# A change to a kernel

A Trainium2 kernel in raw Bass for eight cores. Each change is traced through the code before it is run; then its result is given, and at the end why.

## The inputs

From the reference program:

~~~python
D_MODEL = 1024
BATCH = 2
SEQ = 16384
DEPTH = 2
DEC_BATCH = 8
DEC_SEQ = 16
PAST_LEN = 1024
CHUNK = 64
WINDOW = 128
N_WIN_CHUNKS = WINDOW // CHUNK
HEAD_DIM = 64
N_Q_HEADS = 8
N_KV_HEADS = 2
GROUP = N_Q_HEADS // N_KV_HEADS
ATTN_WIDTH = N_Q_HEADS * HEAD_DIM
KV_WIDTH = N_KV_HEADS * HEAD_DIM
POOL_WINDOWS = (2, 4, 8, 16)
N_POOL_GROUPS = 4
POOL_WIDTH = 512
POOL_GROUP_DIM = POOL_WIDTH // N_POOL_GROUPS
POOL_MAXW = max(POOL_WINDOWS)
POOL_HIST = POOL_MAXW - 1
N_BRANCHES = 2
IN_WIDTH = ATTN_WIDTH + 2 * KV_WIDTH + POOL_WIDTH + N_BRANCHES * D_MODEL
D_FF = 2816
CONV_WIDTH = 3
CONV_HIST = CONV_WIDTH - 1
EPS = 1e-6
NEG_INF = -1e30
kernel_name = "hybrid_streaming_swa_pool_convffn_step"
def setup_inputs(seed: int = 0) -> dict:
    key = jax.random.key(seed)
    ks = jax.random.split(key, 24)
    def nrm(k, shape, scale):
        return jax.random.normal(k, shape, jnp.float32) * scale
    return {
        'x_prompt': nrm(ks[0], (BATCH, SEQ, D_MODEL), 1.0),
        'x_sample': nrm(ks[1], (DEC_BATCH, DEC_SEQ, D_MODEL), 1.0),
        'cache_k': nrm(ks[2], (DEPTH, DEC_BATCH, WINDOW, N_KV_HEADS, HEAD_DIM), 1.0),
        'cache_v': nrm(ks[3], (DEPTH, DEC_BATCH, WINDOW, N_KV_HEADS, HEAD_DIM), 1.0),
        'state_pool': nrm(ks[4], (DEPTH, DEC_BATCH, POOL_HIST, POOL_WIDTH), 1.0),
        'state_conv': nrm(ks[5], (DEPTH, DEC_BATCH, CONV_HIST, 2 * D_FF), 1.0),
        'norm_mix': 1.0 + nrm(ks[6], (DEPTH, D_MODEL), 0.05),
        'w_in': nrm(ks[7], (DEPTH, D_MODEL, IN_WIDTH), D_MODEL ** -0.5),
        'q_norm': 1.0 + nrm(ks[8], (DEPTH, HEAD_DIM), 0.05),
        'k_norm': 1.0 + nrm(ks[9], (DEPTH, HEAD_DIM), 0.05),
        'sinks': nrm(ks[10], (DEPTH, N_Q_HEADS), 1.0),
        'w_pool': nrm(ks[11], (DEPTH, N_POOL_GROUPS, POOL_GROUP_DIM, POOL_GROUP_DIM), POOL_GROUP_DIM ** -0.5),
        'pool_scale': 1.0 + nrm(ks[12], (DEPTH, POOL_WIDTH), 0.05),
        'w_br_attn': nrm(ks[13], (DEPTH, ATTN_WIDTH, D_MODEL), ATTN_WIDTH ** -0.5),
        'w_br_pool': nrm(ks[14], (DEPTH, POOL_WIDTH, D_MODEL), POOL_WIDTH ** -0.5),
        'gate_bias': nrm(ks[15], (DEPTH, N_BRANCHES, D_MODEL), 0.01),
        'w_out': nrm(ks[16], (DEPTH, D_MODEL, D_MODEL), D_MODEL ** -0.5),
        'norm_ffn': 1.0 + nrm(ks[17], (DEPTH, D_MODEL), 0.05),
        'w_up': nrm(ks[18], (DEPTH, D_MODEL, 2 * D_FF), D_MODEL ** -0.5),
        'conv_w': nrm(ks[19], (DEPTH, CONV_WIDTH, 2 * D_FF), CONV_WIDTH ** -0.5),
        'conv_b': nrm(ks[20], (DEPTH, 2 * D_FF), 0.01),
        'w_down': nrm(ks[21], (DEPTH, D_FF, D_MODEL), D_FF ** -0.5),
    }
~~~

## The kernel

This version passes the check below. Parts that the changes do not touch are left out, as marked.

~~~python
from contextlib import ExitStack
import numpy as np
import concourse.bass as bass
import concourse.mybir as mybir
from concourse.bass_utils import run_bass_kernel_spmd
F32 = mybir.dt.float32
BF16 = mybir.dt.bfloat16
ACTF = mybir.ActivationFunctionType
ALU = mybir.AluOpType
NCORES = 8
D = 1024
KT = 8
OWN = 4096
HALO = 384
TS = 16
TP = HALO + OWN
TT = TP + TS
EPS = 1e-6
DFF = 2816
NCH = 44
NJ = 22
PVL = 222
NXS = 4
NFG = 9
FW = 480
N0 = HALO + TS
NE = 194 + TS
MIX_UNITS = [("kv", 2048), ("q", 4096), ("pin", 4096), ("eg0", 4096), ("eg1", 4096), ("eg2", 4096), ("eg3", 4096),
             ("bra", 4096), ("brp", 4096), ("out0", 4096), ("out1", 4096)]
FFN_UNITS = [(f"up{f}", 4096) for f in range(11)] + [(f"dn{u}", 4096 if u < 5 else 2048) for u in range(6)]
UNITS = MIX_UNITS + FFN_UNITS
SIZE = dict(UNITS)
NU = len(UNITS)
UIDX = {n: i for i, (n, _) in enumerate(UNITS)}
OFF_G = [0, 8]
OFF_GB = 16
OFF_PS = 32
OFF_CW = [36, 80, 124]
OFF_CB = 168
OFF_GQ = 212
OFF_GK = 213
OFF_SK = 214
class Banks:
    def __init__(self, n=8):
        self.n = n
        self.clock = 0
        self.rel = {b: b - n for b in range(n)}
        self.busy = set()
        self.old = {}
    def get(self):
        b = min((b for b in range(self.n) if b not in self.busy), key=lambda x: self.rel[x])
        self.busy.add(b)
        return b
    def pair(self):
        c = [b for b in range(0, self.n, 2) if b not in self.busy and b + 1 not in self.busy]
        if not c:
            c = [b for b in range(self.n - 1) if b not in self.busy and b + 1 not in self.busy]
        b = min(c, key=lambda x: max(self.rel[x], self.rel[x + 1]))
        self.busy |= {b, b + 1}
        return b
    def put(self, *bs):
        for b in bs:
            self.clock += 1
            self.busy.discard(b)
            self.rel[b] = self.clock
# ... lines 66 to 76 left out
    g.N, g.PE, g.samp = N0, HALO, HALO
# ... lines 78 to 81 left out
    g.tiles = [0, 128, 256]
# ... lines 83 to 88 left out
        g.N = g.PE = 384 if l == 1 and i == 1 else 512
        g.C0, g.lead0, g.samp = 0, 0, None
        g.nsegs = g.rsegs = [(0, g.N, t)]
        g.tiles = list(range(0, g.N, 128))
# ... lines 93 to 107 left out
        g.samp = i == 0
# ... lines 109 to 123 left out
    def __init__(self):
        self.n = 0
        self.ends = {}
    def take(self, ended_by, slot=None):
        if slot is None:
            slot = self.n % NXS
            self.n += 1
        prev = self.ends.get(slot)
        self.ends[slot] = (f"xs{slot}", ended_by) if ended_by[0] == "st" else ("dve_xn", ended_by)
        return slot, prev
def order_of_work(mg, fg, nm):
    sl = Slots()
    out = []
    add = out.append
    ncast = [0]
    def cast():
        if ncast[0] < len(CASTS):
            add(("cast", ncast[0]))
            ncast[0] += 1
    def load(J, p, slot=None):
        J.slot[p], prev = sl.take((J.k, 2 * p + 1), slot)
        add(("load", J, p, prev))
    def rload(g, p, slot=None):
        g.slot[p], prev = sl.take(("st", g.k, p), slot)
        add(("rload", g, p, prev))
    def loads(J):
        for p in range(4):
            load(J, p)
    def scales(J):
        add(("root", J))
        for p in range(4):
            add(("scale", J, p))
    def projections(G, pooled=True):
        parts = [[("qk", G, "k"), ("sq", G, "k")]]
        for j in range(4):
            parts.append(([("pin", G, 3 - j), ("win", G, 3 - j)] if pooled else []) + [("qk", G, j), ("rms", G, "k" if j == 0 else j - 1), ("sq", G, j)]
                         + ([("dT", G, 4 - j)] if pooled and j else []))
        vs = list(range(len(G.tiles))) + (["s"] if G.samp else [])
        parts.append([("v", G, t) for t in vs[:2]])
        parts.append([("rms", G, 3)] + [("v", G, t) for t in vs[2:]] + ([("dT", G, 0)] if pooled else [])
                     + ([("pins", G)] if G.samp else []) + [("state", G)])
        return parts
    def att(G):
        n = len(G.att)
        steps = [[] for _ in range(2 * n + 1)]
        for a in range(n):
            steps[2 * a].append(("S", G, a))
            steps[2 * a + 1].append(("PV", G, a))
            steps[2 * a + 2].insert(0, ("T", G, a))
        return steps
    def att_close(*Gs):
        A = [(G, a) for G in Gs for a in range(len(G.att))]
        steps = []
        for i in range(len(A) + 2):
            steps.append(([("T",) + A[i - 2]] if 0 <= i - 2 < len(A) else []) + ([("PV",) + A[i - 1]] if 0 <= i - 1 < len(A) else [])
                         + ([("S",) + A[i]] if i < len(A) else []))
        return steps
    def mixer(l, i, steps):
        G, last = mg[l][i], i == 8
        job = nm[l, "f", 0] if last else nm[l, "m", i + 2] if 1 <= i <= 6 else None
        steps = list(steps)
        if last:
            for n in ("up0", "up1", "up2"):
                add(("wload", l, n))
        if job is not None:
            loads(job)
        for m in range(KT):
            add(("E", G, m))
            if steps:
                out.extend(steps.pop(0))
            if m in (1, 3, 5) and 1 <= i <= 7:
                cast()
            if job is not None:
                if 1 <= m <= 4:
                    add(("stat", job, m - 1))
                if m == 5:
                    add(("fold2", job))
                if m == 6:
                    add(("fold3", job))
            if last and m in (1, 3, 5):
                add(("wload", l, f"up{(m + 5) // 2}"))
                add(("wload", l, f"up{(m + 11) // 2}"))
        if last:
            add(("wload", l, "up9"))
            add(("wload", l, "up10"))
        if job is not None:
            scales(job)
        for p in range(4):
            rload(G, p)
        add(("F", G, 0, 0))
        while steps:
            out.extend(steps.pop(0))
        add(("F", G, 0, 1))
        for c in range(4):
            add(("Fx", G, c))
        add(("F", G, 1, 0))
        for c in range(4, 8):
            add(("Fx", G, c))
    def ffn_up(l, g, mid):
        for j in range(NJ):
            add(("up", g, j, 0))
            add(("up", g, j, 1))
            if j > 0:
                add(("gelu", g, j - 1))
            mid(j)
        add(("gelu", g, NJ - 1))
        if g.last or g.samp:
            add(("cstate", g))
# ... lines 232 to 247 left out
    def head():
        G0, G1, G2 = mg[0][0:3]
        n0, n1, n2 = (nm[0, "m", i] for i in range(3))
        for p in range(4):
            add(("x2k", n0, p))
        scales(n0)
        out.extend([("qk", G0, "k"), ("sq", G0, "k")])
        out.extend([("v", G0, t) for t in (0, 1, 2, "s")])
        add(("rms", G0, "k"))
        for p in range(4):
            add(("x2k", n1, p))
        scales(n1)
        add(("xe", G0))
        out.extend([("qk", G1, "k"), ("sq", G1, "k"), ("v", G1, 0), ("v", G1, 1), ("rms", G1, "k"), ("v", G1, 2), ("v", G1, 3)])
        for p in range(4):
            load(n2, p)
        for j in (3, 2, 1, 0):
            out.extend([("pin", G0, j), ("win", G0, j)])
        for j in (3, 2, 1):
            add(("pin", G1, j))
        for p in range(4):
            add(("stat", n2, p))
            add(("dT", G0, 3 - p))
        add(("pins", G0))
        add(("state", G0))
        for j in range(4):
            out.extend([("qk", G0, j), ("rms", G0, j - 1) if j else ("wpt", 0), ("sq", G0, j)])
        add(("rms", G0, 3))
        add(("fold2", n2))
        steps = att_close(G0)
        for j in range(4):
            out.extend([("qk", G1, j)] + ([("rms", G1, j - 1)] if j else []) + [("sq", G1, j)])
            if j == 0:
                add(("fold3", n2))
            if j in (1, 3):
                out.extend(steps.pop(0))
            add(("win", G1, 3 - j))
            add(("dT", G1, 3 - j))
            if j == 2:
                add(("pin", G1, 0))
                scales(n2)
        add(("rms", G1, 3))
        out.extend([("qk", G2, "k"), ("sq", G2, "k")])
        for j in range(4):
            out.extend([("pin", G2, 3 - j), ("win", G2, 3 - j), ("qk", G2, j), ("rms", G2, "k" if j == 0 else j - 1), ("sq", G2, j)])
            if j:
                add(("dT", G2, 4 - j))
            if steps:
                out.extend(steps.pop(0))
        out.extend([("v", G2, 0), ("v", G2, 1), ("rms", G2, 3), ("v", G2, 2), ("v", G2, 3), ("dT", G2, 0)])
        for g in range(4):
            add(("fold", 0, g))
    def change():
        g = fg[0][8]
        G0, G1, G2 = mg[1][0:3]
        n0, n1, n2 = (nm[1, "m", i] for i in range(3))
# ... lines 304 to 338 left out
        load(n2, 3, 3)
        for c in range(4):
            add(("dnx", g, c))
        for p in projections(G0):
            out.extend(p)
        add(("xe", G0))
        for p in range(4):
            if p < 3:
                add(("pin", G1, 3 - p))
            add(("stat", n2, p))
        add(("wpt", 1))
        steps = att_close(G0, G1)
# ... lines 351 to 373 left out
        for f in range(4):
            add(("fold", 1, f))
    for l in range(2):
        if l == 0:
            head()
        for i in range(9):
            steps = []
            if i < 8 and (i > 0 or l == 0):
                steps = att(mg[l][i + 1])
            mixer(l, i, steps)
            if 1 <= i <= 6:
                for p in projections(mg[l][i + 2]):
# ... lines 386 to 409 left out
CASTS = [(0, n) for n, _ in FFN_UNITS] + [(1, n) for n, _ in UNITS]
BASE = 16512
END = 229344
def build(marks, final):
    nc = bass.Bass("TRN2", target_bir_lowering=False)
    def din(name, shape, dt=F32):
        return nc.dram_tensor(name, list(shape), dt, kind="ExternalInput").ap()
    def dout(name, shape, dt=F32):
        return nc.dram_tensor(name, list(shape), dt, kind="ExternalOutput").ap()
# ... lines 419 to 443 left out
    xm = [nc.dram_tensor(f"xm{l}", [KT, 128, TT], F32, kind="Internal").ap() for l in range(2)]
    x1 = nc.dram_tensor("x1", [KT, 128, TT], F32, kind="Internal").ap()
    wb = nc.dram_tensor("wb", [2 * NU, 128, 4096], BF16, kind="Internal").ap()
    with ExitStack() as es:
        off = {}
        def tile(name, shape, dt, at_):
            n = (int(np.prod(shape[1:])) * (4 if dt == F32 else 2) + 31) // 32 * 32
            off[name] = (at_, at_ + n)
            assert at_ + n <= END, name
            return nc.alloc_sbuf_tensor_at(name, list(shape), dt, offset=at_)
        top = [BASE]
        def sb(name, shape, dt):
            t = tile(name, shape, dt, top[0])
            top[0] = off[name][1]
            return t
# ... lines 459 to 474 left out
        nhl = sb("nhl", [128, 2, 512], BF16)
        sqx = [sb(f"sqx{i}", [128, 512], F32) for i in range(3)]
# ... lines 477 to 479 left out
        def mixw(n):
            wt[n] = sb("w_" + n, [128, SIZE[n]], BF16)
# ... lines 482 to 488 left out
        PT = [sb(f"PT{i}", [128, 2, 1024], BF16) for i in range(2)]
        pinb = [sb(f"pinb{i}", [128, 528], F32) for i in range(3)]
        win = [sb(f"win{i}", [128, 528], F32) for i in range(2)]
# ... lines 492 to 494 left out
        wpt = sb("wpt_s", [128, 512], BF16)
# ... lines 496 to 526 left out
        M = off["mixT"][0]
        onesf = tile("onesf", [128, 128], F32, off["aT0"][0])
        srt = [tile(f"srt{i}", [128, 512], F32, off[f"tg0{i}"][0]) for i in range(2)]
        sq = [tile(f"sq{i}", [128, 512], BF16, off[f"tg1{i}"][0]) for i in range(2)]
# ... lines 531 to 546 left out
        psb = es.enter_context(nc.psum_tensor("psb", [128, 8, 512], F32))
        def pvc(l, o, n=1):
            return pv[:, l * PVL + o: l * PVL + o + n]
        def wv(n, k):
            return wt[n][:, 0:SIZE[n]].rearrange("p (k c) -> p k c", k=k)
        mg = [mixer_groups(l) for l in range(2)]
        fg = [ffn_groups(l) for l in range(2)]
        xn, aT, dT = [xn0, xn1], [aT0, aT1], [dT0, dT1]
# ... lines 555 to 586 left out
        for l in range(2):
            for g in mg[l]:
                J = nm[l, "m", g.i] = Norm()
# ... lines 590 to 592 left out
            for g in fg[l]:
                J = nm[l, "f", g.i] = Norm()
# ... lines 595 to 597 left out
        for (l, kind, i), J in nm.items():
            J.src = ("xT" if l == 0 else "x1") if kind == "m" else f"xm{l}"
            J.A, J.B = min(s[0] for s in J.segs), max(s[1] for s in J.segs)
            J.slot = {}
        AG = order_of_work(mg, fg, nm)
        dram = {"xT": xT, "x1": x1, "xm0": xm[0], "xm1": xm[1]}
        def stored_by(src, t, n):
            if src == "xT":
                return []
            gs, segs = (mg[int(src[2])], "rsegs") if src[1] == "m" else (fg[0], "osegs")
            return [g for g in gs for (a, b, u) in (g.rsegs if segs == "rsegs" else g.osegs) if u < t + n and t < u + b - a]
        def rows(x, p, t, n):
            return x[2 * p:2 * p + 2, :, t:t + n].rearrange("k p t -> p k t")
        sems, value, bank = {}, {}, {}
        def sem(name):
            if name not in sems:
                sems[name] = es.enter_context(nc.semaphore(name))
            return sems[name]
        def up(name, key, n=1):
            value[name] = value.get(name, 0) + n
            marks[name, key] = value[name]
            return sem(name), n
        def at(name, key):
            assert not final or (name, key) in marks, (name, key)
            return sem(name), marks.get((name, key), 0)
        sq_turn = {it[1:]: i for i, it in enumerate([it for it in AG if it[0] == "sq"])}
        sq_at = list(sq_turn)
# ... lines 625 to 630 left out
        def span_of(G, c):
            return 0 if c == "k" else G.C0
        def flat(G):
            return G.i < 3
        PB = Banks()
        def pe(e):
            def take(key, *ended):
                b = PB.get()
                bank[key] = b
                old = PB.old.get(b)
                PB.old[b] = ended
                return b, old
            e.wait_ge(*at("dve_const", 0))
            for it in AG:
                k, G = it[0], it[1]
                if k == "x2k":
# ... lines 647 to 652 left out
                    for h in range(2):
                        kk = 2 * p + h
                        e.wait_ge(*at("dve_x2" if h else "act_x2", (J.k, kk)))
                        e.matmul(out=psb[:, b, J.A:J.B], lhsT=onesf[:, :], rhs=sqx[kk % 3][:, J.A:J.B],
                                 start=kk == 0, stop=kk == 7).then_inc(*up("pe_x2", (J.k, kk)))
                elif k == "root" and G.keep is None:
# ... lines 659 to 662 left out
                    e.matmul(out=psb[:, b, G.A:G.B], lhsT=ones[:, :], rhs=nhl[:, 0, G.A:G.B],
                             start=True, stop=True).then_inc(*up("pe_norm", G.k))
                elif k == "scale" and it[2] == 3:
                    PB.put(bank["n", G.k])
                elif k == "qk":
# ... lines 668 to 672 left out
                        e.wait_ge(*at(*old))
                    if G.first and c in ("k", 0):
                        e.wait_ge(*at(f"w{G.l}_{n}", G.l))
                    for kk in range(KT):
                        if c == "k":
                            e.wait_ge(*at("dve_xn", (G.k, kk)))
                        ins = e.matmul(out=psb[:, b, a:G.N], lhsT=w[:, kk, col:col + 128], rhs=G.X[:, kk, a:G.N],
                                       start=kk == 0, stop=kk == KT - 1)
                    ins.then_inc(*up("pe_qk", (G.k, c)))
                elif k == "rms":
# ... lines 683 to 688 left out
                    e.matmul(out=psb[:, b, a:G.N], lhsT=bones[:, :], rhs=sq[s][:, a:G.N],
                             start=True, stop=True).then_inc(*up("pe_rms", (G.k, c)))
                    PB.put(b)
                    PB.put(bank["qk", G.k, c])
# ... lines 693 to 704 left out
                elif k == "pin":
# ... lines 706 to 714 left out
                    for kk in range(KT):
                        ins = e.matmul(out=psb[:, b, a:G.N], lhsT=w[:, kk, j * 128:(j + 1) * 128], rhs=G.X[:, kk, a:G.N],
                                       start=kk == 0, stop=kk == KT - 1)
                    ins.then_inc(*up("pe_pin", (G.k, j)))
                    if flat(G):
                        PB.put(b)
# ... lines 721 to 743 left out
                elif k == "PV":
# ... lines 745 to 753 left out
                    if a == 0:
                        e.wait_ge(*at("dve_v", (G.k, "s" if G.samp else len(G.tiles) - 1)))
                        if G.i < 2:
                            e.wait_ge(*at("pool_ones", G.l))
# ... lines 758 to 795 left out
                elif k == "E":
# ... lines 797 to 814 left out
                    for a in (1, 0):
# ... lines 816 to 826 left out
                        if m == 0 and a == 0:
                            e.wait_ge(*at("dve_aT", (G.k, len(G.att) - 1)))
                            if G.i == 0:
                                e.wait_ge(*at(f"w{G.l}_bra", G.l))
# ... lines 831 to 893 left out
        def act(e):
# ... lines 895 to 901 left out
            for it in AG:
                k, G = it[0], it[1]
                if k == "x2k":
# ... lines 905 to 911 left out
                    e.activation(out=sqx[kk % 3][:, J.A:J.B], in_=xst[J.keep][:, kk, J.A:J.B],
                                 func=ACTF.Square).then_inc(*up("act_x2", (J.k, kk)))
                    before = ("pe_x2", (J.k, 7))
                elif k == "stat":
                    J, p = it[1:]
                    s = J.slot[p]
                    if p == 0:
                        e.wait_ge(*at(*before))
                    before = ("pool_hl", (J.k, "sub"))
                    e.wait_ge(*at(f"xs{s}", ("ld", J.k, p)))
                    if J.zero is not None:
                        e.wait_ge(*at("pool_zero", (J.k, p)))
                    for h in range(2):
                        kk = 2 * p + h
                        if kk >= 3:
                            e.wait_ge(*at("pool_x2", (J.k, kk - 2)))
                        b = 0 if kk == 0 else 1 + kk % 2
                        e.activation(out=sqx[b][:, J.A:J.B], in_=xs[s][:, h, J.A:J.B],
                                     func=ACTF.Square).then_inc(*up("act_x2", (J.k, kk)))
                elif k == "fold2":
                    e.wait_ge(*at("pool_x2", (G.k, 7)))
                    for h in range(2):
                        e.activation(out=sqx[1][64 - h * 64:128 - h * 64, G.A:G.B], in_=sqx[0][h * 64:64 + h * 64, G.A:G.B],
                                     func=ACTF.Copy).then_inc(*up("act_fold", (G.k, h)))
                elif k == "fold3":
                    e.wait_ge(*at("pool_hl", (G.k, "sub")))
                    e.activation(out=nhl[0:64, 0, G.A:G.B], in_=nhl[0:64, 1, G.A:G.B],
                                 func=ACTF.Copy).then_inc(*up("act_hl", G.k))
                elif k == "root":
                    o = psb[:, bank["n", G.k], G.A:G.B]
                    if G.keep is None:
                        e.wait_ge(*at("pe_norm", G.k))
                    else:
                        e.wait_ge(*at("pe_x2", (G.k, 7)))
# ... lines 946 to 948 left out
                elif k == "sq":
                    c = it[2]
                    a, n = span_of(G, c), sq_turn[G, c]
                    if c == "k" and G.i >= 3:
                        e.wait_ge(*at("dve_mix", (mg[G.l][G.i - 2].k, 7)))
                    if G.l == 1 and G.first and c == "k":
                        e.wait_ge(*at("pool_mul", ("0f8", NJ - 3)))
                        e.wait_ge(*at("dve_mul", ("0f8", NJ - 1)))
                    e.wait_ge(*at("pe_qk", (G.k, c)))
                    e.activation(out=sq[n % 2][:, a:G.N], in_=psb[:, bank["qk", G.k, c], a:G.N],
                                 func=ACTF.Square).then_inc(*up("act_sq", (G.k, c)))
                elif k == "rms":
                    c = it[2]
                    a, n = span_of(G, c), sq_turn[G, c]
                    if n >= 2:
                        e.wait_ge(*at("dve_qk", (sq_at[n - 2][0].k, sq_at[n - 2][1])))
                    e.wait_ge(*at("pe_rms", (G.k, c)))
                    r = srt[n % 2][:, a:G.N]
                    e.activation(out=r, in_=psb[:, bank["rms", G.k, c], a:G.N], func=ACTF.Ln, bias=epst[:, 0:1],
# ... lines 968 to 970 left out
                elif k == "pin":
# ... lines 972 to 974 left out
                    if n >= 3:
                        P, pj = pin_at[n - 3]
                        e.wait_ge(*at("dve_dT", (P.k, pj)))
                        e.wait_ge(*at("pool_ph", (P.k, pj)))
                    e.wait_ge(*at("pe_pin", (G.k, j)))
                    if G.own:
                        e.activation(out=pb[:, 16:16 + G.N], in_=psb[:, b, 0:G.N], func=ACTF.Copy).then_inc(*up("act_pin", (G.k, j)))
# ... lines 982 to 1005 left out
                elif k == "E":
# ... lines 1007 to 1010 left out
                    if m == 0 and G.i + 1 < 9:
                        e.wait_ge(*at("dve_qk", (mg[G.l][max(2, G.i + 1)].k, 3)))
                    if n >= 2:
                        P, pm = mix_at[n - 2]
# ... lines 1015 to 1042 left out
                elif k == "wload":
                    l, n = it[1:]
                    i = l * NU + UIDX[n]
                    if n == "up0":
                        e.wait_ge(*at("pe_out", (mg[l][7].k, 7)))
                        e.wait_ge(*at("dve_res", (mg[l][7].k, 7)))
                        e.wait_ge(*at("pool_ph", (mg[l][8].k, 0)))
                        for st in ("st_kp", "st_ph", "st_kn", "st_pss"):
                            e.wait_ge(*at(st, l))
                        e.wait_ge(*at("st_o32", (mg[l][8].k, 3)))
                    elif n == "up9":
                        e.wait_ge(*at("dve_mix", (mg[l][8].k, 7)))
                    elif n == "dn0":
                        e.wait_ge(*at("pe_out", (mg[l][8].k, 7)))
                    elif n in ("kv", "q", "pin"):
                        e.wait_ge(*at("pe_up", ("0f8", {"kv": 1, "q": 3, "pin": 5}[n], 1)))
                    elif n == "eg0":
                        e.wait_ge(*at("dve_xn", (mg[1][2].k, 3)))
                    elif n == "brp":
                        e.wait_ge(*at("pe_dn", ("0f8", 7)))
# ... lines 1063 to 1067 left out
                    e.wait_ge(*at("dve_dn", (G.k, m)))
                    e.dma_start(out=yT_o[m, :, G.t0 - HALO:G.t0 - HALO + G.n], in_=xs[G.slot[p]][:, 1, 0:G.n]).then_inc(
                        *up("y_act", m, 16))
        def dve(e):
            e.memset(onesf[:], 1.0 / D)
            e.memset(epst[:], EPS)
            e.memset(ones[:], 1.0 / D)
# ... lines 1075 to 1079 left out
            for it in AG:
                k, G = it[0], it[1]
                if k == "x2k":
# ... lines 1083 to 1089 left out
                    x = xst[J.keep][:, kk, J.A:J.B]
                    e.tensor_tensor(out=sqx[kk % 3][:, J.A:J.B], in0=x, in1=x, op=ALU.mult).then_inc(*up("dve_x2", (J.k, kk)))
                elif k == "scale":
                    J, p = it[1:]
                    if p == 0:
                        if J.k == "1m1":
                            e.wait_ge(*at("pe_up", ("0f8", 7, 1)))
                        if J.lead0:
                            e.memset(J.dst[:, :, 0:J.lead0], 0.0)
                        e.wait_ge(*at("act_root", J.k))
                    X, o = (xs[J.slot[p]], 0) if J.keep is None else (xst[J.keep], 2 * p)
                    for h in range(2):
                        kk = 2 * p + h
                        e.scalar_tensor_tensor(out=J.dst[:, kk, J.A:J.B], in0=X[:, o + h, J.A:J.B], scalar=pvc(J.l, OFF_G[J.ni] + kk),
                                               in1=psb[:, bank["n", J.k], J.A:J.B], op0=ALU.mult, op1=ALU.mult).then_inc(
                            *up("dve_xn", (J.k, kk)))
                elif k == "xe":
                    e.wait_ge(*at("dve_xn", (G.k, 7)))
                    e.tensor_copy(out=xE[:, :, 0:G.N - G.C0], in_=G.X[:, :, G.C0:G.N]).then_inc(*up("dve_xe", G.k))
                elif k == "rms":
                    c = it[2]
                    r, b = srt[sq_turn[G, c] % 2], bank["qk", G.k, c]
                    if c == "k" and G.i >= 3:
                        P = mg[G.l][G.i - 1]
                        e.wait_ge(*at("pe_s", (P.k, len(P.att) - 1, 1)))
                    if c == "k" and G.l == 1 and (G.samp or G.last):
                        e.wait_ge(*at("st_kn" if G.samp else "st_kp", 0))
# ... lines 1117 to 1127 left out
                elif k == "v":
# ... lines 1129 to 1131 left out
                    if t == 0 and G.i >= 3:
                        P = mg[G.l][G.i - 1]
                        e.wait_ge(*at("pe_pv", (P.k, len(P.att) - 1)))
                    if t == "s" or (G.last and t == 3):
                        if (G.l, t) != (0, "s"):
                            e.wait_ge(*at("st_o32", (G0_.k, "s") if G.l == 0 else (GL.k, 3) if t == "s" else (mg[1][0].k, "s")))
                        e.wait_ge(*at("pe_v", (G.k, t)))
                        e.tensor_copy(out=o32[0:n, :], in_=src)
# ... lines 1140 to 1208 left out
                elif k == "PV":
                    a = it[2]
                    n, pi, b = G.att[a][1], att_turn[G, a] % 2, bank["pv", G.k, a]
                    O = psb[0:n, b:b + 2, 0:260].rearrange("p g (h e) -> p g h e", h=4)
# ... lines 1213 to 1224 left out
                elif k == "T":
# ... lines 1226 to 1228 left out
                    e.wait_ge(*at("pe_t", (G.k, a)))
                    e.tensor_copy(out=G.eA[:, :, col - G.off:col - G.off + n], in_=o[:, 0:4, 0:n]).then_inc(*up("dve_aT", (G.k, a)))
                elif k == "fold":
                    l, f = it[1:]
# ... lines 1233 to 1257 left out
                elif k == "up":
# ... lines 1259 to 1261 left out
                    b = bank["up", G.k, j, h]
                    e.wait_ge(*at("act_st" if G.last or G.samp else "act_ev", (G.k, j, h)))
                    e.scalar_tensor_tensor(out=u, in0=psb[:, b, 1:1 + G.NN], scalar=pvc(G.l, OFF_CW[1] + c), in1=u,
                                           op0=ALU.mult, op1=ALU.add).then_inc(*up("dve_tap1", (G.k, j, h)))
# ... lines 1266 to 1299 left out
        for (G, j) in pin_at:
            win_first[G, j] = 1 - z
            z = win_last[G, j] = (1 - z + j) % 2
        def first_load(e, n, parts=1):
            h = SIZE[n] // parts
            for i in range(parts):
                e.dma_start(out=wt[n][:, i * h:(i + 1) * h], in_=wun[UIDX[n], :, i * h:(i + 1) * h]).then_inc(*up("w0_" + n, 0, 16))
        def pool(e):
# ... lines 1308 to 1316 left out
            first_load(e, "pin", 2)
            e.wait_ge(*at("xs1", ("ld", mg[0][2].k, 1)))
            first_load(e, "q", 2)
            e.dma_start(out=ident[:], in_=ident_d).then_inc(*up("c_ident", 0, 16))
            e.dma_start(out=kcache[:], in_=ckT_d[0]).then_inc(*up("kcache", 0, 16))
            e.dma_start(out=Vcache[:, :, 0:64], in_=cv_d[0]).then_inc(*up("Vcache", 0, 16))
            for n in ("brp", "eg0", "bra", "eg1", "eg2", "eg3"):
                first_load(e, n)
            e.wait_ge(*at("dve_xn", (mg[0][1].k, 7)))
            first_load(e, "out0")
            for it in AG:
# ... lines 1328 to 1330 left out
                    if prev:
                        e.wait_ge(*at(*prev))
                    e.memset(xs[J.slot[p]][:, :, J.zero[0]:J.zero[1]], 0.0).then_inc(*up("pool_zero", (J.k, p)))
                elif k == "stat":
                    J, p = it[1:]
                    for h in range(2):
                        kk = 2 * p + h
                        if kk == 0:
                            continue
                        e.wait_ge(*at("act_x2", (J.k, kk)))
                        if kk > 1:
                            e.wait_ge(*at("pool_x2", (J.k, kk - 1)))
                        e.tensor_tensor(out=sqx[0][:, J.A:J.B], in0=sqx[0][:, J.A:J.B], in1=sqx[1 + kk % 2][:, J.A:J.B],
                                        op=ALU.add).then_inc(*up("pool_x2", (J.k, kk)))
                elif k == "fold2":
                    A, B = G.A, G.B
                    e.wait_ge(*at("act_fold", (G.k, 1)))
                    e.tensor_tensor(out=sqx[0][:, A:B], in0=sqx[0][:, A:B], in1=sqx[1][:, A:B], op=ALU.add).then_inc(*up("pool_hl", (G.k, "sum")))
                    if G in norm_before:
                        e.wait_ge(*at("pe_norm", norm_before[G].k))
                    e.wait_ge(*at("pool_hl", (G.k, "sum")))
                    e.tensor_copy(out=nhl[:, 1, A:B], in_=sqx[0][:, A:B]).then_inc(*up("pool_hl", (G.k, "high")))
                    e.wait_ge(*at("pool_hl", (G.k, "high")))
                    e.tensor_tensor(out=nhl[:, 0, A:B], in0=sqx[0][:, A:B], in1=nhl[:, 1, A:B],
                                    op=ALU.subtract).then_inc(*up("pool_hl", (G.k, "sub")))
                elif k == "win":
                    j = it[2]
                    i = pin_turn[G, j]
                    pb, n = pinb[i % 3], G.N if G.own else G.PE - G.C0
                    if G.own:
                        P = mg[G.l][G.i - 1]
# ... lines 1362 to 1388 left out
                elif k == "E" and G.l == 0 and G.i == 0 and it[2] == 0:
                    e.wait_ge(*at("pe_s", (mg[0][1].k, len(mg[0][1].att) - 1, 1)))
                    first_load(e, "out1")
                elif k == "cast":
# ... lines 1393 to 1432 left out
                    e.memset(Vg0[:, 2, :, 64:66], 1.0)
                    e.tensor_copy(out=Vg0[:, 0:2, :, 64:66].rearrange("p t g e -> p (t g) e"),
                                  in_=hvt[:, 0:1].unsqueeze(1).to_broadcast([128, 4, 2])).then_inc(*up("pool_ones", 1))
        norm_before = {}
        js = [it[1] for it in AG if it[0] == "fold2"]
        for a, b in zip(js, js[1:]):
            norm_before[b] = a
        def sp(e):
            e.dma_start(out=pv[:, 0:PVL], in_=pvec[:, 0:PVL]).then_inc(*up("c_pv", 0, 16))
            e.dma_start(out=xst[0][:, 0:2, :], in_=x0p[0]).then_inc(*up("xst0_0", 0, 16))
# ... lines 1443 to 1550 left out
def build_nc():
    marks = {}
    build(marks, False)
    return build(marks, True)
def _fm(a, k):
    C = a.shape[1]
    return np.ascontiguousarray(a.reshape(k, 128, C).transpose(1, 0, 2)).reshape(128, k * C)
def _pack_units(w_in, w_br_attn, w_br_pool, w_out, w_up, w_down):
    out = np.zeros((2 * NU, 128, 4096), np.float32)
    def put(l, n, a):
        out[l * NU + UIDX[n], :, 0:a.shape[1]] = a
# ... lines 1562 to 1616 left out
_NC_CACHE = {}
def kernel(x_prompt, x_sample, cache_k, cache_v, state_pool, state_conv,
# ... lines 1619 to 1623 left out
    wpt = np.ascontiguousarray(f(w_pool).transpose(0, 3, 1, 2)).reshape(2, 128, 512)
    pvt = _pack_vec(f(norm_mix), f(norm_ffn), f(gate_bias), f(pool_scale), f(conv_w), f(conv_b), f(q_norm), f(k_norm), f(sinks))
    expA, expB, ident, inv_any, inv_first = _const_tables()
    B = x_prompt.shape[0]
# ... lines 1628 to 1652 left out
    R = res.results
# ... lines 1654 to 1661 left out
    def kfix(a):
        return np.ascontiguousarray(a.transpose(0, 2, 1)).reshape(2, a.shape[2], 2, 64)
    def pfix(a):
        return np.ascontiguousarray(a[:, :, :, 1:16].transpose(0, 3, 2, 1)).reshape(2, 15, 512)
    def cfix(a):
        return np.ascontiguousarray(a.transpose(0, 3, 2, 1)).reshape(2, 2, NCH * 128)
# ... lines 1668 to 1680 left out
~~~

## The check

Each version is built for the chip and then run in the instruction-level simulator with its race detector on. The run must end, and the outputs must be finite and agree with the reference within bounds. A version can fail by a data race, a semaphore race, a deadlock, NaN or inf, wrong values, a read of memory that it has not written, or a refusal by the build. The simulator fills memory that was never written with NaN and refuses most reads of bytes that still belong to an earlier tile.

## Change 1, to the kernel above

~~~diff
--- before.py
+++ after.py
@@ -154,15 +154,16 @@
         for p in range(4):
             add(("scale", J, p))
     def projections(G, pooled=True):
-        parts = [[("qk", G, "k"), ("sq", G, "k")]]
-        for j in range(4):
-            parts.append(([("pin", G, 3 - j), ("win", G, 3 - j)] if pooled else []) + [("qk", G, j), ("rms", G, "k" if j == 0 else j - 1), ("sq", G, j)]
-                         + ([("dT", G, 4 - j)] if pooled and j else []))
-        vs = list(range(len(G.tiles))) + (["s"] if G.samp else [])
-        parts.append([("v", G, t) for t in vs[:2]])
-        parts.append([("rms", G, 3)] + [("v", G, t) for t in vs[2:]] + ([("dT", G, 0)] if pooled else [])
-                     + ([("pins", G)] if G.samp else []) + [("state", G)])
-        return parts
+        vs = [("v", G, t) for t in list(range(len(G.tiles))) + (["s"] if G.samp else [])]
+        def p(j):
+            return [("pin", G, j), ("win", G, j)] if pooled else []
+        def d(j):
+            return [("dT", G, j)] if pooled else []
+        def q(c):
+            return [("qk", G, c), ("sq", G, c)]
+        return [q("k"), p(3) + q(0) + [("rms", G, "k")], p(2) + q(1) + [("rms", G, 0)], p(1) + q(2) + d(3) + [("rms", G, 1)],
+                q(3) + p(0) + d(2) + ([] if pooled else vs[:2]) + [("rms", G, 2)], (vs[:2] if pooled else []) + [("rms", G, 3)] + d(1) + vs[2:] + d(0)
+                + ([("pins", G)] if G.samp else []) + [("state", G)]]
     def att(G):
         n = len(G.att)
         steps = [[] for _ in range(2 * n + 1)]
@@ -263,40 +264,35 @@
             load(n2, p)
         for j in (3, 2, 1, 0):
             out.extend([("pin", G0, j), ("win", G0, j)])
-        for j in (3, 2, 1):
-            add(("pin", G1, j))
-        for p in range(4):
-            add(("stat", n2, p))
-            add(("dT", G0, 3 - p))
-        add(("pins", G0))
-        add(("state", G0))
-        for j in range(4):
-            out.extend([("qk", G0, j), ("rms", G0, j - 1) if j else ("wpt", 0), ("sq", G0, j)])
-        add(("rms", G0, 3))
-        add(("fold2", n2))
-        steps = att_close(G0)
-        for j in range(4):
-            out.extend([("qk", G1, j)] + ([("rms", G1, j - 1)] if j else []) + [("sq", G1, j)])
-            if j == 0:
+        add(("dT", G0, 3))
+        for j in (3, 2, 1, 0):
+            if j:
+                add(("dT", G0, j - 1))
+                out.extend([("pin", G1, j), ("win", G1, j)])
+            add(("stat", n2, 3 - j))
+        out.extend([("pins", G0), ("state", G0), ("fold2", n2), ("wpt", 0)])
+        Q = [(G, c) for c in range(4) for G in (G0, G1)]
+        for n in range(10):
+            if n < 8:
+                out.extend([("qk",) + Q[n], ("sq",) + Q[n]])
+            if n >= 2:
+                add(("rms",) + Q[n - 2])
+            if n == 0:
                 add(("fold3", n2))
-            if j in (1, 3):
-                out.extend(steps.pop(0))
-            add(("win", G1, 3 - j))
-            add(("dT", G1, 3 - j))
-            if j == 2:
-                add(("pin", G1, 0))
+            if n == 2:
                 scales(n2)
-        add(("rms", G1, 3))
-        out.extend([("qk", G2, "k"), ("sq", G2, "k")])
-        for j in range(4):
-            out.extend([("pin", G2, 3 - j), ("win", G2, 3 - j), ("qk", G2, j), ("rms", G2, "k" if j == 0 else j - 1), ("sq", G2, j)])
-            if j:
-                add(("dT", G2, 4 - j))
+            if n % 2 and n < 8:
+                add(("dT", G1, 3 - n // 2))
+            if n == 1:
+                out.extend([("pin", G1, 0), ("win", G1, 0)])
+        steps = att_close(G0, G1)
+        for part in projections(G2):
+            out.extend(part)
             if steps:
                 out.extend(steps.pop(0))
-        out.extend([("v", G2, 0), ("v", G2, 1), ("rms", G2, 3), ("v", G2, 2), ("v", G2, 3), ("dT", G2, 0)])
         for g in range(4):
             add(("fold", 0, g))
+        return steps
     def change():
         g = fg[0][8]
         G0, G1, G2 = mg[1][0:3]
@@ -339,9 +335,9 @@
         load(n2, 3, 3)
         for c in range(4):
             add(("dnx", g, c))
+        add(("xe", G0))
         for p in projections(G0):
             out.extend(p)
-        add(("xe", G0))
         for p in range(4):
             if p < 3:
                 add(("pin", G1, 3 - p))
@@ -374,12 +370,9 @@
         for f in range(4):
             add(("fold", 1, f))
     for l in range(2):
-        if l == 0:
-            head()
+        begun = head() if l == 0 else []
         for i in range(9):
-            steps = []
-            if i < 8 and (i > 0 or l == 0):
-                steps = att(mg[l][i + 1])
+            steps = begun if i == 0 else att(mg[l][i + 1]) if i < 8 else []
             mixer(l, i, steps)
             if 1 <= i <= 6:
                 for p in projections(mg[l][i + 2]):
@@ -599,6 +592,7 @@
             J.src = ("xT" if l == 0 else "x1") if kind == "m" else f"xm{l}"
             J.A, J.B = min(s[0] for s in J.segs), max(s[1] for s in J.segs)
             J.slot = {}
+            J.adds = "dve" if J.k == "0m2" else "pool"
         AG = order_of_work(mg, fg, nm)
         dram = {"xT": xT, "x1": x1, "xm0": xm[0], "xm1": xm[1]}
         def stored_by(src, t, n):
@@ -673,10 +667,13 @@
                         e.wait_ge(*at(*old))
                     if G.first and c in ("k", 0):
                         e.wait_ge(*at(f"w{G.l}_{n}", G.l))
+                    if G.i == 0 and c == 0:
+                        e.wait_ge(*at("dve_xe", G.k))
+                    X, O = (G.X, 0) if c == "k" else (G.eX, G.off)
                     for kk in range(KT):
                         if c == "k":
                             e.wait_ge(*at("dve_xn", (G.k, kk)))
-                        ins = e.matmul(out=psb[:, b, a:G.N], lhsT=w[:, kk, col:col + 128], rhs=G.X[:, kk, a:G.N],
+                        ins = e.matmul(out=psb[:, b, a:G.N], lhsT=w[:, kk, col:col + 128], rhs=X[:, kk, a - O:G.N - O],
                                        start=kk == 0, stop=kk == KT - 1)
                     ins.then_inc(*up("pe_qk", (G.k, c)))
                 elif k == "rms":
@@ -917,24 +914,24 @@
                     s = J.slot[p]
                     if p == 0:
                         e.wait_ge(*at(*before))
-                    before = ("pool_hl", (J.k, "sub"))
+                    before = (f"{J.adds}_hl", (J.k, "sub"))
                     e.wait_ge(*at(f"xs{s}", ("ld", J.k, p)))
                     if J.zero is not None:
                         e.wait_ge(*at("pool_zero", (J.k, p)))
                     for h in range(2):
                         kk = 2 * p + h
                         if kk >= 3:
-                            e.wait_ge(*at("pool_x2", (J.k, kk - 2)))
+                            e.wait_ge(*at(f"{J.adds}_x2s", (J.k, kk - 2)))
                         b = 0 if kk == 0 else 1 + kk % 2
                         e.activation(out=sqx[b][:, J.A:J.B], in_=xs[s][:, h, J.A:J.B],
                                      func=ACTF.Square).then_inc(*up("act_x2", (J.k, kk)))
                 elif k == "fold2":
-                    e.wait_ge(*at("pool_x2", (G.k, 7)))
+                    e.wait_ge(*at(f"{G.adds}_x2s", (G.k, 7)))
                     for h in range(2):
                         e.activation(out=sqx[1][64 - h * 64:128 - h * 64, G.A:G.B], in_=sqx[0][h * 64:64 + h * 64, G.A:G.B],
                                      func=ACTF.Copy).then_inc(*up("act_fold", (G.k, h)))
                 elif k == "fold3":
-                    e.wait_ge(*at("pool_hl", (G.k, "sub")))
+                    e.wait_ge(*at(f"{G.adds}_hl", (G.k, "sub")))
                     e.activation(out=nhl[0:64, 0, G.A:G.B], in_=nhl[0:64, 1, G.A:G.B],
                                  func=ACTF.Copy).then_inc(*up("act_hl", G.k))
                 elif k == "root":
@@ -954,6 +951,8 @@
                     if G.l == 1 and G.first and c == "k":
                         e.wait_ge(*at("pool_mul", ("0f8", NJ - 3)))
                         e.wait_ge(*at("dve_mul", ("0f8", NJ - 1)))
+                    if n >= 2:
+                        e.wait_ge(*at("pe_rms", (sq_at[n - 2][0].k, sq_at[n - 2][1])))
                     e.wait_ge(*at("pe_qk", (G.k, c)))
                     e.activation(out=sq[n % 2][:, a:G.N], in_=psb[:, bank["qk", G.k, c], a:G.N],
                                  func=ACTF.Square).then_inc(*up("act_sq", (G.k, c)))
@@ -1068,6 +1067,32 @@
                     e.wait_ge(*at("dve_dn", (G.k, m)))
                     e.dma_start(out=yT_o[m, :, G.t0 - HALO:G.t0 - HALO + G.n], in_=xs[G.slot[p]][:, 1, 0:G.n]).then_inc(
                         *up("y_act", m, 16))
+        norm_before = {}
+        js = [it[1] for it in AG if it[0] == "fold2"]
+        for a, b in zip(js, js[1:]):
+            norm_before[b] = a
+        def add_squares(e, J, p):
+            for h in range(2):
+                kk = 2 * p + h
+                if kk == 0:
+                    continue
+                e.wait_ge(*at("act_x2", (J.k, kk)))
+                if kk > 1:
+                    e.wait_ge(*at(f"{J.adds}_x2s", (J.k, kk - 1)))
+                e.tensor_tensor(out=sqx[0][:, J.A:J.B], in0=sqx[0][:, J.A:J.B], in1=sqx[1 + kk % 2][:, J.A:J.B],
+                                op=ALU.add).then_inc(*up(f"{J.adds}_x2s", (J.k, kk)))
+        def halves_of_sum(e, J):
+            A, B = J.A, J.B
+            e.wait_ge(*at("act_fold", (J.k, 1)))
+            e.tensor_tensor(out=sqx[0][:, A:B], in0=sqx[0][:, A:B], in1=sqx[1][:, A:B],
+                            op=ALU.add).then_inc(*up(f"{J.adds}_hl", (J.k, "sum")))
+            if J in norm_before:
+                e.wait_ge(*at("pe_norm", norm_before[J].k))
+            e.wait_ge(*at(f"{J.adds}_hl", (J.k, "sum")))
+            e.tensor_copy(out=nhl[:, 1, A:B], in_=sqx[0][:, A:B]).then_inc(*up(f"{J.adds}_hl", (J.k, "high")))
+            e.wait_ge(*at(f"{J.adds}_hl", (J.k, "high")))
+            e.tensor_tensor(out=nhl[:, 0, A:B], in0=sqx[0][:, A:B], in1=nhl[:, 1, A:B],
+                            op=ALU.subtract).then_inc(*up(f"{J.adds}_hl", (J.k, "sub")))
         def dve(e):
             e.memset(onesf[:], 1.0 / D)
             e.memset(epst[:], EPS)
@@ -1094,6 +1119,9 @@
                     if p == 0:
                         if J.k == "1m1":
                             e.wait_ge(*at("pe_up", ("0f8", 7, 1)))
+                        if J.k[1:] == "m2":
+                            e.wait_ge(*at("pe_pin", (J.k[0] + "m0", 0)))
+                            e.wait_ge(*at("dve_xe", J.k[0] + "m0"))
                         if J.lead0:
                             e.memset(J.dst[:, :, 0:J.lead0], 0.0)
                         e.wait_ge(*at("act_root", J.k))
@@ -1103,6 +1131,10 @@
                         e.scalar_tensor_tensor(out=J.dst[:, kk, J.A:J.B], in0=X[:, o + h, J.A:J.B], scalar=pvc(J.l, OFF_G[J.ni] + kk),
                                                in1=psb[:, bank["n", J.k], J.A:J.B], op0=ALU.mult, op1=ALU.mult).then_inc(
                             *up("dve_xn", (J.k, kk)))
+                elif k == "stat" and G.adds == "dve":
+                    add_squares(e, G, it[2])
+                elif k == "fold2" and G.adds == "dve":
+                    halves_of_sum(e, G)
                 elif k == "xe":
                     e.wait_ge(*at("dve_xn", (G.k, 7)))
                     e.tensor_copy(out=xE[:, :, 0:G.N - G.C0], in_=G.X[:, :, G.C0:G.N]).then_inc(*up("dve_xe", G.k))
@@ -1331,28 +1363,10 @@
                     if prev:
                         e.wait_ge(*at(*prev))
                     e.memset(xs[J.slot[p]][:, :, J.zero[0]:J.zero[1]], 0.0).then_inc(*up("pool_zero", (J.k, p)))
-                elif k == "stat":
-                    J, p = it[1:]
-                    for h in range(2):
-                        kk = 2 * p + h
-                        if kk == 0:
-                            continue
-                        e.wait_ge(*at("act_x2", (J.k, kk)))
-                        if kk > 1:
-                            e.wait_ge(*at("pool_x2", (J.k, kk - 1)))
-                        e.tensor_tensor(out=sqx[0][:, J.A:J.B], in0=sqx[0][:, J.A:J.B], in1=sqx[1 + kk % 2][:, J.A:J.B],
-                                        op=ALU.add).then_inc(*up("pool_x2", (J.k, kk)))
-                elif k == "fold2":
-                    A, B = G.A, G.B
-                    e.wait_ge(*at("act_fold", (G.k, 1)))
-                    e.tensor_tensor(out=sqx[0][:, A:B], in0=sqx[0][:, A:B], in1=sqx[1][:, A:B], op=ALU.add).then_inc(*up("pool_hl", (G.k, "sum")))
-                    if G in norm_before:
-                        e.wait_ge(*at("pe_norm", norm_before[G].k))
-                    e.wait_ge(*at("pool_hl", (G.k, "sum")))
-                    e.tensor_copy(out=nhl[:, 1, A:B], in_=sqx[0][:, A:B]).then_inc(*up("pool_hl", (G.k, "high")))
-                    e.wait_ge(*at("pool_hl", (G.k, "high")))
-                    e.tensor_tensor(out=nhl[:, 0, A:B], in0=sqx[0][:, A:B], in1=nhl[:, 1, A:B],
-                                    op=ALU.subtract).then_inc(*up("pool_hl", (G.k, "sub")))
+                elif k == "stat" and G.adds == "pool":
+                    add_squares(e, G, it[2])
+                elif k == "fold2" and G.adds == "pool":
+                    halves_of_sum(e, G)
                 elif k == "win":
                     j = it[2]
                     i = pin_turn[G, j]
@@ -1433,10 +1447,6 @@
                     e.memset(Vg0[:, 2, :, 64:66], 1.0)
                     e.tensor_copy(out=Vg0[:, 0:2, :, 64:66].rearrange("p t g e -> p (t g) e"),
                                   in_=hvt[:, 0:1].unsqueeze(1).to_broadcast([128, 4, 2])).then_inc(*up("pool_ones", 1))
-        norm_before = {}
-        js = [it[1] for it in AG if it[0] == "fold2"]
-        for a, b in zip(js, js[1:]):
-            norm_before[b] = a
         def sp(e):
             e.dma_start(out=pv[:, 0:PVL], in_=pvec[:, 0:PVL]).then_inc(*up("c_pv", 0, 16))
             e.dma_start(out=xst[0][:, 0:2, :], in_=x0p[0]).then_inc(*up("xst0_0", 0, 16))
~~~

### Trace

1. The diff, in order.
- `projections`: pin, qk, sq, rms, v and dT items reordered; `sq` may run one turn further ahead of `rms`.
- `head`: G1's wins now precede `pins`/`state` of G0; the q projections of G0 and G1 alternate; `att_close(G0, G1)` is spread over `projections(G2)` and the remainder is returned.
- `change`: `xe` moves before `projections(G0)`.
- Main loop: mixer 0 receives the returned steps.
- `J.adds`: "dve" for `0m2`, else "pool".
- PE `qk`: for c other than "k" it reads `G.eX` at offset `G.off`, after `dve_xe`.
- ACT `stat`, `fold2`, `fold3`: semaphores renamed to `{adds}_x2s` and `{adds}_hl`; `sq` gains a wait on `pe_rms`.
- `norm_before` moves up; `add_squares` and `halves_of_sum` are shared by DVE and Pool.
- DVE `scale` of an m2 job: waits on `pe_pin` and `dve_xe` of m0.

2. Does the narrow read of xE use the right columns? `xe` copies `G.X[:, :, G.C0:G.N]` to `xE[:, :, 0:G.N - G.C0]`. `NE = 194 + TS` is 210 and `N0` is 400, which gives C0 = 190 in layer 0. For c = 0..3, `span_of` gives a = C0, and the read is `a - O:G.N - O`. With O = 190 that is 0:210, ending at NE. The assignments of `eX` and `off` are left out, but `G.eA[:, :, col - G.off:...]` uses the same convention. For other groups, the "k" pass has already waited on all eight `dve_xn`. The first read of xE is guarded by `if G.i == 0 and c == 0: e.wait_ge(*at("dve_xe", G.k))`, and c = 1..3 follow on the same PE queue.

3. Is `xe` before every reader in the order, so that the wait can be met? In the head, `add(("xe", G0))` stands after `scales(n1)`, long before the Q loop. In `change` the diff moves it before `projections(G0)`. Left where it was, the new wait would have put DVE's rms items of G0 ahead of the copy they depend on, so the move is necessary. It needs `dve_xn` of 1m0, produced earlier on DVE.

4. Can scale of m2 overwrite G0.X while G0 still reads it? In the head, `scales(n2)` comes at n == 2, with G0's q passes 2 and 3 still to come, but those read xE. The remaining readers are qk "k", v, the pins and `xe`; the scale waits on `pe_pin` of `0m0`, 0 and on `dve_xe`. In layer 1, `projections(G0)` puts v after pin 0, so that wait alone does not cover v. The scale also waits on `act_root`, which waits on `pe_norm`, a matmul behind the v matmuls: n2's stat items come after `projections(G0)`. The Trainium skill's TensorE page states that matmuls start and complete in program order. The v reads are therefore finished.

5. Is the sq double buffer safe? Q turns: n = 0 writes one half, n = 1 the other, and n = 2 returns to the first while rms of Q[0] is issued after it. `sq` now waits on `pe_rms` of `sq_at[n - 2]`. On PE the order is qk Q[2], rms Q[0]; of the squares, rms Q[0] needs only the earlier sq Q[0], so no cycle forms through them. A middle trip, n = 5, waits on turn n - 2, already issued on PE at the preceding trips or just after this qk. At n = 8 and 9 only rms remains. `srt` is protected by `dve_qk` of n - 2. At most three qk banks, one rms bank and the norm bank are live here, below eight.

6. Does the change of adder leave a semaphore with two producers or a missing mark? For `0m2`, DVE increments `dve_x2s` and `dve_hl`; for every other job that has `stat` and `fold2` items Pool increments `pool_x2s` and `pool_hl`. The old x2k names `dve_x2` and `act_x2` stay separate. ACT's `before` becomes `dve_hl` "sub" after 0m2, so the next job's first square follows DVE's last read of sqx, and Pool's first add follows `act_x2`. `norm_before` starts with 0m2, which has no predecessor; 0m3 waits on `pe_norm` of 0m2. PE's norm matmul has hidden waits; `act_hl` already follows "sub". The order from sub to fold3 is visible. All DVE operands are SBUF tiles starting at partition 0.

7. Does the earlier win of G1 make a cycle among Pool, DVE and ACT? Pin turns: G0 3,2,1,0 are 0..3; G1 3,2,1,0 are 4..7. ACT pin 3 waits on `dve_dT` of turn 0, pin 4 on turn 1, pin 5 on turn 2, pin 6 on turn 3, and pin 7 on turn 4. In the list, dT(G0, 3) and dT(G0, 2) precede pin 4, dT(G0, 1) precedes pin 5, dT(G0, 0) precedes pin 6, and dT(G1, 3) at n = 1 precedes pin 7. Pin 3 precedes dT(G0, 3) as before, but that dT needs only win turn 0.

8. Pool may stall at win turn 5 or 6 until dT(G1, 3) or dT(G1, 2), at n = 1 and n = 3. Does DVE need Pool before then? The adds of 0m2's squares, which sat on Pool, are now on DVE, so ACT's `fold2` and DVE's halves need no Pool item queued behind those wins. The code of `pins` and `state` is left out; whether DVE waits on Pool there before n = 1 cannot be seen. No printed line closes a cycle.

9. Attention: can G2's q overwrite q of G0 before S reads it? New step 2, with S of a third G0 chunk if one exists, follows `rms` 0 of G2; formerly it preceded it. The q buffers and DVE's q waits are in left-out lines, so this stays open. K and v of G2 were already written before G1's S under the old order, when `att(G1)` ran in mixer 0, and the printed i >= 3 waits exclude G2.

10. Are the steps of G0 complete before `E` of G0? The old head emitted at most six G0 steps without returning any, so n + 2 is at most 6. Six parts of `projections(G2)` pop six combined steps, which include T of G0's last chunk at index n + 1. The rest goes into mixer 0, whose `while steps` loop drains it before mixer 1. PE's wait on `dve_aT` is met by items ahead of it.

11. Weighing. The riskiest new access is the m2 scale over G0.X; `pe_pin`, `dve_xe` and the `act_root` to `pe_norm` chain close it. The renamed semaphores are consistent in every printed use, and the sq buffer gained the wait its new lag needs. Open points are the hidden q-buffer wait for G2 and hidden Pool waits around `pins`; a race or a hang there is possible but not shown. The forecast is a pass.

Verdict before the run: it passes the check (chance of passing: 66 in 100).

### Result

The version passed the check.

## Why change 1 passed

A near version failed with a data race:

~~~text
RaceCondition: Single-core race (core 0)
WRITE(sq0_128) without proper synchronization with prior op READ(sq0_128) which is PE instruction #187, but this WRITE is only synchronized with PE instructions through #186.
Prior Instruction I-409 :  PE Matmult out=[dt.float32@psb_set+1726:[[4096, 128], [1, 210]]] in=[dt.bfloat16@sq0_128_set+190:[[512, 128], [1, 210]], dt.bfloat16@bones_s_49_set:[[128, 128], [1, 128]]] start_tensor_calc=True stop_tensor_calc=True tile_size=(128, 128) tile_position=(0, 0)  update:S[pe_rms]++1
[cut]
~~~

From that version to this one (the hunks that bear on the fault; 6 others are left out):

~~~diff
--- before.py
+++ after.py
@@ -951,4 +952,6 @@
                         e.wait_ge(*at("pool_mul", ("0f8", NJ - 3)))
                         e.wait_ge(*at("dve_mul", ("0f8", NJ - 1)))
+                    if n >= 2:
+                        e.wait_ge(*at("pe_rms", (sq_at[n - 2][0].k, sq_at[n - 2][1])))
                     e.wait_ge(*at("pe_qk", (G.k, c)))
                     e.activation(out=sq[n % 2][:, a:G.N], in_=psb[:, bank["qk", G.k, c], a:G.N],
~~~

The most fragile place is the two-slot buffer `sq[n % 2]` in the new `head` loop. Trip n emits `qk` and `sq` of `Q[n]` before `rms` of `Q[n - 2]`. ACT therefore reaches the square that refills a slot before its own `rms` item, which waits on `pe_rms`, for the matmul that still reads that slot. `pe_qk` does not help: on PE the `qk` matmuls of `Q[2]` come just before the `rms` matmul of `Q[0]`, so their count proves only what is ahead of it.

The near version lacks `e.wait_ge(*at("pe_rms", (sq_at[n - 2][0].k, sq_at[n - 2][1])))`. Its message fits: the read is a PE matmul on `bones_s` over `sq0` columns 190 to 399, updating `pe_rms`, as PE #187, and the write is synchronized only through #186. That is likely `rms` of (G0, 0) against `sq` of (G0, 1); the message does not name the writing item.

The older order put `rms` of the previous pass before `sq`, so ACT's `pe_rms` wait protected the slot. The rule comes from the code and message; the Trainium skill's overview says engines run in parallel and are ordered only by semaphores.

On a chip. No chip run of this version is shown, and a pass in the simulator leaves that open.

The trace in hindsight. The forecast was right. Step 5 decided it: it saw that `rms` of `Q[0]` follows `sq` of `Q[2]` and named the added `pe_rms` wait, although step 11 ranked the m2 scale as riskier. Step 1 is false in "G1's wins now precede": only wins 3, 2 and 1 do; win 0 is added at n == 1, after `pins` and `state`. Step 8's stall "at win turn 5 or 6" is a guess, as the win waits are left out. Steps 2 and 9 also rested on left-out lines; the near message's 190 and 210 bear out step 2's C0 and width. The pass settles, for the simulator, step 8's doubt about a hang around `pins` and step 9's about G2's q.

To carry over. When a reorder lets the producer of a two-slot buffer reach turn n before its own wait on the reader of turn n - 2, look for a new wait on that reader; a count from an earlier matmul on the reader's queue does not cover it.
